# A change to a kernel

A Trainium2 kernel in raw Bass. Each change is traced through the code before it is run; then its result is given, and at the end why.

## The inputs

From the reference program:

~~~python
D_MODEL = 1024
BATCH = 1
SEQ = 256
DEPTH = 1
DEC_BATCH = 8
DEC_SEQ = 4
PAST_LEN = 2048
PAGE_SIZE = 128
D_PLE = 256
MIX_A = D_MODEL // 2
MIX_B = D_MODEL - MIX_A
H_A = 4
DV_A = MIX_A // H_A
DK_A = DV_A // 2
H_B = 4
DV_B = MIX_B // H_B
DK_B = DV_B
N_EXPERTS = 32
TOP_K = 4
D_FF = D_MODEL
SWIGLU_LIMIT = 7.0
SWIGLU_ALPHA = 1.702
CHUNK = 64
EXPERT_BLOCK = 128
LN_EPS = 1e-5
NORM_EPS = 1e-6
LB_FLOOR = 1e-20
DEEPNORM_ALPHA = (2 * DEPTH) ** 0.25
DEEPNORM_BETA = (8 * DEPTH) ** -0.25
SPLIT_SIZES = (H_A * DK_A, H_A * DK_A, MIX_A, MIX_A, H_A, H_A, H_B * DK_B, H_B * DK_B, MIX_B, MIX_B)
N_IN = sum(SPLIT_SIZES)
SPLIT_POINTS = tuple(int(s) for s in np.cumsum(SPLIT_SIZES)[:-1])
kernel_name = 'mlstm_hgrn2_moe_deepnorm_step'
~~~

The reference program's inputs, by name, type and shape:

~~~text
x_prompt: float32 [1, 256, 1024]
x_sample: float32 [8, 4, 1024]
state_mlstm_C: float32 [1, 8, 4, 64, 128]
state_mlstm_n: float32 [1, 8, 4, 64]
state_mlstm_m: float32 [1, 8, 4]
state_hgrn_S: float32 [1, 8, 4, 128, 128]
p_prompt: float32 [1, 1, 256, 256]
p_sample: float32 [1, 8, 4, 256]
ln_in_g: float32 [1024]
ln_in_b: float32 [1024]
w_in: float32 [1, 1024, 3592]
mlstm_ig_bias: float32 [1, 4]
mlstm_fg_bias: float32 [1, 4]
mlstm_norm_g: float32 [1, 512]
hgrn_lb_logits: float32 [1, 512]
hgrn_norm_g: float32 [1, 512]
w_out: float32 [1, 1024, 1024]
ln1_g: float32 [1, 1024]
ln1_b: float32 [1, 1024]
w_router: float32 [1, 1024, 32]
b_router: float32 [1, 32]
w_gate: float32 [1, 32, 1024, 1024]
b_gate: float32 [1, 32, 1024]
w_up: float32 [1, 32, 1024, 1024]
b_up: float32 [1, 32, 1024]
w_down: float32 [1, 32, 1024, 1024]
b_down: float32 [1, 32, 1024]
w_ple_gate: float32 [1, 1024, 1024]
w_ple_proj: float32 [1, 256, 1024]
ln2_g: float32 [1, 1024]
ln2_b: float32 [1, 1024]
~~~

## The kernel

This version passes the check below. Parts that the changes do not touch are left out, as marked.

~~~python
from contextlib import ExitStack
import numpy as np
import concourse.bass as bass
from concourse import mybir
F32 = mybir.dt.float32
BF16 = mybir.dt.bfloat16
I32 = mybir.dt.int32
U32 = mybir.dt.uint32
U8 = mybir.dt.uint8
ALU = mybir.AluOpType
ACT = mybir.ActivationFunctionType
AX_X = mybir.AxisListType.X
P = 128
D = 1024
KT = D // P
NP, NSEQ, TS = 256, 8, 4
NS = NSEQ * TS
QW = D // 4
NT = NP + NS
TILES = [(0, P), (P, P), (NP, NS)]
H = 4
DKA, DV = 64, 128
NE, TOPK = 32, 4
DPLE = 256
BLK = 64
NPAIR = NE // 2
# ... lines 27 to 40 left out
LAST_UNITS, LAST_BANKS = (0, 2, 1, 3, 4), (6, 7, 4, 5, 0)
CB_BANKS = (6, 7, 6, 7, 6)
# ... lines 43 to 54 left out
LAST = NPAIR - 1
# ... lines 56 to 84 left out
    for n, half in enumerate(LEVELS):
# ... lines 86 to 98 left out
def trunk_step(nc, a, o):
# ... lines 100 to 106 left out
    def quarters(rows):
        return [rows[:, q * QW:(q + 1) * QW] for q in range(4)]
    p_src = [a["p_prompt"][0, 0, 0:P, :], a["p_prompt"][0, 0, P:NP, :],
             a["p_sample"].rearrange("l b t d -> (l b t) d")]
    y_dst = [o[0][0, 0:P, :], o[0][0, P:NP, :], o[1].rearrange("b t d -> (b t) d")]
    with ExitStack() as ctx:
# ... lines 113 to 131 left out
        S = Semaphores()
# ... lines 133 to 136 left out
        xs, xq = sb("xs", [P, 2, D]), sb("xq", [P, QW])
        lnq, ln_q = sb("lnq", [P, 4, 6]), sb("ln_q", [P, 2, QW])
# ... lines 139 to 144 left out
        gb_rows, gb, shift = sb("gb_rows", [2 * KT, P]), sb("gb", [P, 2 * KT]), sb("shift", [P, 4])
        mv = sb("mv", [P, 3, 4])
# ... lines 147 to 149 left out
        G = sb("G", [P, H, NT])
        KB, QB = sb("KB", [P, H, NT]), sb("QB", [P, H, NT])
        GB, OA = sb("GB", [P, H, NT]), sb("OA", [P, H, NT])
        QK = sb("QK", [P, 4, NT])
        T = [sb("T0", [P, H, NT])]
        EM = sb("EM", [P, H, NT])
# ... lines 156 to 232 left out
        g_s = over("g_s", [P, D], "G", 20480, "EM")
# ... lines 234 to 243 left out
        ln2_g, ln2_b = ple_w
        ps = ctx.enter_context(nc.psum_tensor("ps", [P, 8, 512], F32))
# ... lines 246 to 302 left out
        def columns(i, half, bank):
            if i < 2:
                return [(ps[:, bank, :], slice(half * 512, (half + 1) * 512))]
            return [(ps[NS * q:NS * q + NS, bank, 0:256], slice(q * 256, (q + 1) * 256)) for q in (2 * half, 2 * half + 1)]
        def out_bank(i, half):
            return 2 * i + half if i < 2 else 4
        def first_xT(i, q):
            t0, r = TILES[i]
# ... lines 311 to 319 left out
        def _(sp):
            used = [0]
            for i in range(2):
                sp.dma_start(xs[:, i, :], x_src[i]).then_inc(S[f"x_in{i}"], 16)
            for q, x in enumerate(quarters(x_src[2])):
                sp.dma_start(xq[q * NS:(q + 1) * NS, :], x).then_inc(S["x_in2"], 16)
            sp.dma_start(cf[:, 0:CF_FIRST], a["const_f"][:, 0:CF_FIRST]).then_inc(S["ident_in"], 16)
            for n, v in enumerate(("ln_in_g", "ln_in_b")):
                sp.dma_start(gb_rows[n * KT:(n + 1) * KT, :], a[v].rearrange("(k p) -> k p", k=KT)).then_inc(S["ident_in"], 16)
            def unit_free(v):
                if v == 7:
                    return sp.wait_ge(S["slots_used"], PRE + 2)
                stage, r = divmod(v - NPLACE, 4)
                if r >= 2:
                    p, w = STAGES[stage]
                    return sp.wait_ge(S[("gate_mm", "up_mm", "y_mm")[w]], 4 * (p + 1))
                sp.wait_ge(S["slots_used"], PRE + 3 + 2 * stage + r)
            def unit_load(v):
                p, w = STAGES[v // 4]
                sp.dma_start(place_at(place_of(v)).rearrange("p k n -> p (k n)"),
                             w_four[w][2 * p + v % 2, v % 4 // 2]).then_inc(unit_sem(v), 16)
            def ring_load(src, split):
                n, s = used[0], used[0] % RING
                if n >= RING:
                    sp.wait_ge(S["slots_used"], n - RING + 1)
                dst = ring[:, s, :].rearrange("p (k n) -> p k n", k=2) if split else ring[:, s, :]
                sp.dma_start(dst, src).then_inc(slot_full[s], 16)
                used[0] += 1
            for n, c0 in enumerate(W_GROUPS):
                if n == 1:
                    sp.dma_start(cf[:, CF_FIRST:], a["const_f"][:, CF_FIRST:]).then_inc(S["const_in"], 16)
                    for v, dst in (("ln_in_g", ln_g), ("ln_in_b", ln_b)):
                        sp.dma_start(dst[:, :], a[v].partition_broadcast(P)).then_inc(S["ln1_in"], 16)
# ... lines 353 to 356 left out
            for q in range(2):
                sp.wait_ge(S["slots_used"], 26 + 2 * q)
                sp.dma_start(ring[:, 2 * q:2 * q + 2, :].rearrange("p k n -> p (k n)"), w_two[0][q, 0]).then_inc(slot_full[0], 16)
            sp.wait_ge(S["c_out"], 16 * H)
            sp.dma_start(two[0][:, :, :].rearrange("p k n -> p (k n)"), w_two[0][0, 1]).then_inc(two_full[0], 16)
            for n in range(2):
                sp.wait_ge(S[f"s_out{n}"], 16)
            unit_load(2)
            sp.wait_ge(S["slots_used"], 32)
            unit_load(3)
            sp.wait_ge(S["slots_used"], PRE)
            unit_load(4)
            sp.wait_ge(S["out_mm"], 6)
            sp.dma_start(two[1][:, :, :].rearrange("p k n -> p (k n)"), w_two[0][1, 1]).then_inc(two_full[1], 16)
            sp.wait_ge(S["x_norm"], 6)
            sp.wait_ge(S["router_mm"], 2)
            unit_load(5)
            sp.wait_ge(S["st_mm"], 3)
# ... lines 375 to 380 left out
            for half in range(2):
                for q in range(2):
                    v = 4 * len(STAGES) - 2 + q
                    sem = unit_sem(v) if half == 0 else slot_full[1 + q]
                    sp.dma_start(place_at(place_of(v))[:, 2 * half:2 * half + 2, :].rearrange("p k n -> p (k n)"),
                                 w_two[2][2 * LAST + q, 2 + half]).then_inc(sem, 16)
            def extra_weights(j, e):
                for i, (w, k, q) in enumerate((w, k, q) for w in range(3) for k in range(2) for q in range(2)):
                    v = NPAIR * UNITS_PER + i
                    if i < NPLACE:
                        sp.wait_ge(S["y_mm"], j * 4 + 4 * NPAIR)
                    else:
                        stage, r = divmod(i - NPLACE, 4)
                        if r >= 2:
                            sp.wait_ge(S["gate_mm"], j * 4 + (4 * NPAIR + 4))
                        else:
                            sp.wait_ge(S["slots_used"], j * 6 + (PRE + 3 + 2 * (len(STAGES) + stage) + r))
                    sp.dma_start(place_at(place_of(v)).rearrange("p k n -> p (k n)"),
                                 w_four[w][bass.ds(e[q], 1), k, :, :].rearrange("e p n -> p (e n)")
                                 ).then_inc(unit_sem(v), 16)
            sp.wait_ge(S["pos_ok"], 1)
            extra = sp.value_load(n_exti[0:1, 0:1], min_val=0, max_val=NXP)
            with sp.If(extra > 0):
                with sp.Fori(0, NXP) as j:
                    with sp.If(extra > j):
# ... lines 406 to 418 stand in the diff
            pool.wait_ge(S["ident_in"], 48)
            with nc.allow_non_contiguous_dma(reason="small vectors laid out by partition"):
                pool.dma_start(lb[:, 0, :], a["hgrn_lb_logits"][0].rearrange("(h d) -> d h", d=P)).then_inc(S["vec_in"], 16)
                pool.dma_start(gains[:, 0, :], a["mlstm_norm_g"][0].rearrange("(h d) -> d h", d=P)).then_inc(S["vec_in"], 16)
                pool.dma_start(gains[:, 1, :], a["hgrn_norm_g"][0].rearrange("(h d) -> d h", d=P)).then_inc(S["vec_in"], 16)
                pool.dma_start(r_bias[:, 0:1], a["mlstm_ig_bias"].rearrange("l h -> h l")).then_inc(S["vec_in"], 16)
                pool.dma_start(r_bias[:, 1:2], a["mlstm_fg_bias"].rearrange("l h -> h l")).then_inc(S["vec_in"], 16)
                pool.dma_start(m0[:, 1:1 + NSEQ], a["state_mlstm_m"][0].rearrange("b h -> h b")).then_inc(S["vec_in"], 16)
                pool.dma_start(w_if[:, :, :], w_in[:, :, IF_COL:IF_COL + 2 * H]).then_inc(S["vec_in"], 16)
                pool.wait_ge(S["ln_var"], 1)
                for n, name in enumerate(("b_gate", "b_up")):
                    pool.dma_start(view(T[n], 0, D)[0:NE, :], a[name][0]).then_inc(S["early_in"], 16)
                pool.dma_start(flat(T[3]), a["const_m"]).then_inc(S["early_in"], 16)
                for i, (_, r) in enumerate(TILES):
# ... lines 433 to 495 left out
            for q in range(2):
                pool.wait_ge(S["part_ok"], q + 1)
                out = rests[:, 0, :]
                nc.gpsimd.tensor_tensor(out, out if q else x1[:, 0, :], xb[:, 0, q, :], ALU.subtract).then_inc(S["rest_ok"], 1)
# ... lines 500 to 515 left out
            for n in range(KT + DPLE // P):
                if n == 1:
                    pool.wait_ge(S["bias_mm"], 5)
                if n >= 2:
                    pool.wait_ge(S["ple_mm"], 5 * (n - 1))
                pool.dma_start(ple_w[n % 2][:, :], w_pg[n] if n < KT else w_pp[n - KT]).then_inc(S[f"ple_w_in{n % 2}"], 16)
            pool.wait_ge(S["ple_mm"], 5 * (KT + 1))
            for q in range(2):
# ... lines 524 to 530 stand in the diff
            def slot_ready(n):
                pe.wait_ge(slot_full[n % RING], 16 * (n // RING + 1))
            pe.wait_ge(S["ident_in"], 48)
            def transpose_x(i, first, bank0, x):
                for q in range(2):
                    n = first + 2 * i + q
                    if first:
                        pe.wait_ge(S["xT_ok"], n - 1)
# ... lines 539 to 548 left out
            for i in range(3):
                pe.wait_ge(S["x_norm"], i + 1)
                transpose_x(i, 0, FIRST_BANKS[i], tokens(i))
            pe.wait_ge(S["xT_ok"], 6)
            def project(c, group, j):
                bank = c % 2
# ... lines 555 to 558 left out
                if group is None:
                    pe.wait_ge(S["vec_in"], 16 * 7)
                    for k in range(KT):
                        lo = 64 * (k % 2)
                        mm(ps[lo:lo + H, bank, 0:NT], w_if[:, k, 0:H], xT[:, k, :], start=k < 2, stop=k >= KT - 2)
                        last = mm(ps[lo + 32:lo + 32 + H, bank, 0:NT], w_if[:, k, H:2 * H], xT[:, k, :],
# ... lines 565 to 567 left out
                for k in range(KT):
# ... lines 569 to 572 left out
                    last = mm(ps[:, bank, 0:NT], w, xT[:, k, :], start=k == 0, stop=k == KT - 1)
# ... lines 574 to 577 left out
                if j == 3:
                    pe.wait_ge(S["proj_mm"], c + 1)
                    pe.sem_inc(S["slots_used"], 1)
            def transpose_p():
                pe.wait_ge(S["early_in"], 16 * 6)
                for i, (t0, r) in enumerate(TILES):
# ... lines 584 to 604 left out
            def transpose_v(src, base, banks):
                for i, (t0, r) in enumerate(TILES):
# ... lines 607 to 614 left out
            def gate_columns():
                pe.wait_ge(S["state_in"], 16 * 6)
                pe.wait_ge(S["pT_ok"], 1)
                rows_s = slice(3 * NS, 3 * NS + NSEQ)
# ... lines 619 to 622 left out
                for i, (t0, r) in enumerate(TILES[0:2]):
                    for q, row in enumerate((0, 2, 1)):
# ... lines 625 to 627 left out
                for q, row in enumerate((0, 2, 1)):
# ... lines 629 to 689 left out
            def sample_states(first, last_unit):
                for n in range(first, last_unit):
                    if n >= 3:
                        pe.wait_ge(S["state_added"], n - 2)
                    bank = state_bank(n)
# ... lines 695 to 790 left out
            def project_out(i, half_way=None):
# ... lines 792 to 817 left out
                if i == 2:
                    pe.wait_ge(S["out_mm"], 6)
                    pe.sem_inc(S["slots_used"], 1)
# ... lines 821 to 851 left out
            def transpose_normed(i):
                pe.wait_ge(S["x_norm"], 4 + i)
# ... lines 854 to 898 left out
            def ple_product(n, u):
                i, halves = UNITS[u]
                t0, r = TILES[i]
                if u == 0:
# ... lines 903 to 905 left out
                    pe.wait_ge(S["cb_added"], 5 * (PLE_PAIR0 + n if n < KT else PLE_LAST))
# ... lines 907 to 924 left out
            def all_gates():
                pe.wait_ge(S["cb_added"], 5 * BIAS_PAIR)
# ... lines 927 to 966 left out
            def combine_unit(n, gt, bank=None):
                bank = CB_BANKS[n] if bank is None else bank
# ... lines 969 to 973 left out
                last.then_inc(S["cb_mm"], 1)
            def products(p, bank0, lhs, w, sel_p, after_k, done, halves_last=False):
# ... lines 976 to 988 left out
                for k in range(KT):
# ... lines 990 to 999 left out
                    elif k % 4 == 0:
                        for v in units:
                            if isinstance(p, int):
                                pe.wait_ge(unit_sem(v), unit_full(v))
                            else:
                                pe.wait_ge(unit_sem(v), (p - NPAIR) * 32 + unit_full(v))
# ... lines 1006 to 1022 left out
            def beside_gate(p, k):
# ... lines 1024 to 1041 left out
                elif 1 <= k <= 5:
# ... lines 1043 to 1056 left out
                    else:
                        pe.wait_ge(S["cb_added"], 5 * (p - 1) + n - 1)
                    combine_unit(n, GT[(p - 1) % 3])
            def later_rows(p, n):
                g = p // 2 + 1
                pe.wait_ge(S["OH_ok"], g + 1)
                if n < 2:
                    pe.wait_ge(S["cb_added"], 5 * p)
# ... lines 1065 to 1111 left out
            def beside_last_down(k):
                if 1 <= k <= 5:
                    if k == 1:
                        pe.wait_ge(S["ple_added"], 5 * (KT + 1))
                        pe.wait_ge(S["y_ok"], LAST)
                    else:
                        pe.wait_ge(S["cb_added"], 5 * (LAST - 1) + max(k - 2, 0))
                    combine_unit(k - 1, GT[(LAST - 1) % 3])
            pe.wait_ge(S["hTe_ok"], 2 * LAST)
            products(LAST - 1, 4, lambda k, q: hTe[:, k, 64 * q:64 * q + 64], 2, sel[(LAST - 1) % 2],
                     lambda k: last_h(k), S["y_mm"])
            pe.wait_ge(S["hTe_ok"], 2 * LAST + 2)
            products(LAST, 2, lambda k, q: hTe_last[:, k, 64 * q:64 * q + 64], 2, sel[LAST % 2],
                     beside_last_down, S["y_mm"], True)
            pe.wait_ge(S["cb_added"], 5 * LAST)
            pe.wait_ge(S["y_ok"], NPAIR)
# ... lines 1128 to 1132 left out
            with pe.If(extra > 0):
                with pe.Fori(0, NXP) as j:
                    with pe.If(extra > j):
                        p = j + NPAIR
                        pe.wait_ge(S["cb_added"], j * 5 + 5 * NPAIR)
                        pe.wait_ge(S["OH_ok"], j + (NPAIR // 2 + 1))
                        for n in range(2):
                            gather(4 * n, 4, 5 + n, 0, 128)
                        pe.wait_ge(S["GW_ok"], j + (NPAIR + 1))
                        gates_to_rows(7)
                        pe.wait_ge(S["xTe_ok"], j * 2 + (4 * GATHERS + 6))
                        pe.wait_ge(S["sel_ok"], j + (NPAIR + 1))
# ... lines 1145 to 1148 left out
                        pe.wait_ge(S["hTe_ok"], j * 2 + (2 * NPAIR + 2))
                        products(p, 4, lambda k, q: hTe[:, k, 64 * q:64 * q + 64], 2, sel[0], nothing, S["y_mm"])
                        pe.wait_ge(S["GT_ok"], j + (NPAIR + 1))
                        pe.wait_ge(S["y_ok"], j + (NPAIR + 1))
                        for n in range(5):
                            if n >= 2:
                                pe.wait_ge(S["cb_added"], j * 5 + (5 * NPAIR + n - 1))
# ... lines 1156 to 1158 left out
        def _(act):
            step = Steps(act, S["act_steps"])
            def f(out, in_, func, **kw):
                return nc.scalar.activation(out, in_, func, **kw)
            def norm_scale(i, n):
                act.wait_ge(S["ln_var"], n)
                f(mv[:, i, 2:3], mv[:, i, 1:2], ACT.Sqrt, bias=eps[:, 0:1]).then_inc(S["ln_std"], 1)
            def copy_quarters(g, b):
# ... lines 1167 to 1170 left out
                last.then_inc(S["ln_q_ok"], 1)
            def copy_xT(i, first, bank0):
                t0, r = TILES[i]
                for q in range(2):
# ... lines 1175 to 1180 left out
                    f(dst, src, ACT.Copy).then_inc(S["xT_ok"], 1)
            act.wait_ge(S["setup"], 1)
            f(sums[:, 0:1], eps[:, 0:1], ACT.Sqrt)
            def standardize(i):
                act.wait_ge(S["ln_fac"], i + 1)
                f(tokens(i), tokens(i), ACT.Identity, scale=mv[:, i, 3:4], bias=shift[:, i:i + 1]).then_inc(S["x_norm"], 1)
# ... lines 1187 to 1209 left out
            def decays(n):
# ... lines 1211 to 1213 left out
                f(w, w, ACT.Exp, scale=-1.0).then_inc(S["w_ok"], 1)
            for c, (buf, j) in enumerate(dest):
                act.wait_ge(S["proj_mm"], c + 1)
                if buf is None:
                    for row, lo in ((0, 0), (2, 64), (3, 96)):
                        step(f(rows[:, row, :], ps[lo:lo + H, c % 2, 0:NT], ACT.Copy))
                    f(rows[:, 1, :], ps[32:32 + H, c % 2, 0:NT], ACT.Copy).then_inc(S["proj_ok"], 1)
# ... lines 1221 to 1224 left out
                else:
                    f(buf[:, j, :], ps[:, c % 2, 0:NT], ACT.Copy,
                      scale=DKA ** -0.5 if buf is QK and j >= 2 else 1.0).then_inc(S["proj_ok"], 1)
# ... lines 1228 to 1234 left out
                if c == 4:
                    act.wait_ge(S["gates_by_dve"], 2)
                    f(T[0][:, :, :], G[:, :, :], ACT.Exp, scale=-1.0).then_inc(S["gates_by_act"], 1)
                    act.wait_ge(S["gates_by_dve"], 1)
                    f(lb[:, 1, :], lb[:, 1, :], ACT.Exp).then_inc(S["gates_by_act"], 1)
                if c == 7:
# ... lines 1241 to 1243 left out
                    f(pT[:, :, :], ps[:, 6:8, 0:NT], ACT.Copy).then_inc(S["pT_ok"], 1)
                    act.wait_ge(S["gates_by_dve"], 3)
                    f(G[:, :, :], G[:, :, :], ACT.Ln).then_inc(S["gates_by_act"], 1)
                if c == 9:
# ... lines 1248 to 1251 left out
                    f(rows[:, 2, :], rows[:, 2, :], ACT.Ln, bias=eps[0:H, 2:3]).then_inc(S["gates_by_act"], 1)
                if c == 11:
                    decays(2)
                if c == 12:
# ... lines 1256 to 1258 left out
                    f(rows[:, 1, :], rows[:, 3, :], ACT.Exp, scale=-1.0).then_inc(S["rows_ok"], 1)
# ... lines 1260 to 1274 left out
                if c == 22:
                    act.wait_ge(S["qk_mm"], 2)
                    f(KBq[:, :], ps[:, 3, 0:DV], ACT.Copy).then_inc(S["v_ok"], 1)
                    f(KAq[:, :], ps[:, 3, DV:DV + DKA], ACT.Copy, scale=colsq[:, 1:2]).then_inc(S["v_ok"], 1)
# ... lines 1279 to 1293 left out
                if c == 25:
                    act.wait_ge(S["ssA_ok"], 18)
                    f(fac[:, 9:18], sums[:, 9:18], ACT.Sqrt, scale=1.0 / DV, bias=eps[:, 1:2]).then_inc(S["root_ok"], 1)
            act.wait_ge(S["ssA_ok"], 18)
            def part(i, q):
                if q:
                    act.wait_ge(*((S["rest_ok"], q), (S["later_rest_ok"], 2 * q - 1), (S["later_rest_ok"], 2 * q))[i])
                else:
                    act.wait_ge(S["x_norm"], 4 + i)
                if i < 2:
                    f(xb[:, i, q, :], rests[:, i, :] if q else x1[:, i, :], ACT.Copy).then_inc(S["part_ok"], 1)
                else:
                    f(xbq[:, q, :], rest_q[:, :] if q else x1q[:, :], ACT.Copy).then_inc(S["partq_ok"], 1)
            def copy_sample_rows():
                for n in range(2):
                    act.wait_ge(S["row_mm"], n + 1)
                    f(xb_s[:, :].rearrange("r (k p) -> r k p", k=KT)[:, :, 64 * n:64 * n + 64],
                      by_step(ps[0:3 * NS, ROW_BANKS[n], :]), ACT.Copy).then_inc(S["part_ok"], 1)
            for h in range(H):
                f(T[0][:, h, 0:NP], G[:, h, 0:NP], ACT.Exp, scale=-1.0, bias=G[:, h, NP - 1:NP]).then_inc(S["kd_exp"], 1)
# ... lines 1314 to 1320 left out
            for i in range(2):
                f(KBt[:, i, :], ps[:, KEY_BANKS[i], :], ACT.Copy).then_inc(S["kbt_ok"], 1)
            def state_out(n):
                act.wait_ge(S["st_mm"], n + 1)
                if n == 0:
                    f(sp_s, ps[:, 5, :], ACT.Copy).then_inc(S["st_ok"], 1)
                elif n == 1:
                    f(cp_s, ps[:, 6, 0:2 * DV], ACT.Copy).then_inc(S["st_ok"], 1)
            def gates(i):
                r = TILES[i][1]
                act.wait_ge(S["top_ok"], i + 1)
                f(gate[0:r, i, :], top_v[0:r, i, 0:TOPK], ACT.Exp, bias=neg_v[0:r, i:i + 1],
# ... lines 1333 to 1347 left out
            def copy_rows(n, dst, src):
                act.wait_ge(S["rows_mm"], n + 1)
                f(dst, src.rearrange("p (k s) -> p k s", k=dst.shape[1]), ACT.Copy).then_inc(S["xTe_ok"], 1)
            def copy_gates(n, bank):
                act.wait_ge(S["gt_mm"], n + 1)
                f(GT[n % 3][:, :], ps[:, bank, 0:NT], ACT.Copy).then_inc(S["GT_ok"], 1)
            def swish(p):
                act.wait_ge(S["gl_ok"], p + 1)
                f(h_s[:, :], g_s[:, :], ACT.Sigmoid, scale=SWIGLU_ALPHA).then_inc(S["sg_ok"], 1)
            def copy_h(p, dst=hTe, bank0=0):
                for half in range(2):
                    act.wait_ge(S["ht_mm"], p * 2 + (half + 1))
                    f(dst[:, 4 * half:4 * half + 4, :], ps[:, bank0 + half, :].rearrange("p (j s) -> p j s", j=4),
                      ACT.Copy).then_inc(S["hTe_ok"], 1)
            def copy_y(p):
                act.wait_ge(S["y_mm"], p * 4 + 4)
                f(y_s[:, :], ps[:, 4:6, :].rearrange("p b n -> p (b n)"), ACT.Copy).then_inc(S["y_ok"], 1)
            for n in range(2):
                copy_rows(n, xTe0[:, 4 * n:4 * n + 4, 0:128], ps[:, ROW_BANKS[n], :])
            for p in range(NPAIR):
# ... lines 1368 to 1370 left out
                if 1 <= p < LAST:
                    copy_y(p - 1)
                    if p == PLE_LAST:
                        for i, (_, r) in enumerate(TILES):
# ... lines 1375 to 1382 left out
                if p == BIAS_PAIR:
                    act.wait_ge(S["pt_mm"], 2)
                    f(gates_T[:, :], ps[0:NE, 6, 0:NT], ACT.Copy).then_inc(S["pT_ok"], 1)
# ... lines 1386 to 1391 left out
                copy_h(p, *((hTe_last, 0) if p == LAST else (hTe, 4 if p == LAST - 1 else 0)))
                if p < GATHERS:
                    copy_gates(p + 2, 2)
                if PLE_PAIR0 - 1 <= p < PLE_PAIR0 - 1 + KT:
                    k = p - PLE_PAIR0 + 1
                    act.wait_ge(S["xr_mm"], k + 1)
                    f(xT2[k % 2][:, :], ps[:, 7, 0:NT], ACT.Copy).then_inc(S["xr_ok"], 1)
            copy_y(LAST - 1)
# ... lines 1400 to 1405 stand in the diff
                with act.Fori(0, NXP) as j:
                    with act.If(extra > j):
                        p = j + NPAIR
                        for n in range(2):
                            act.wait_ge(S["rows_mm"], j * 2 + (4 * GATHERS + 5 + n))
                            f(xTe0[:, 4 * n:4 * n + 4, 0:128], ps[:, 5 + n, :].rearrange("p (k s) -> p k s", k=4),
                              ACT.Copy).then_inc(S["xTe_ok"], 1)
                        act.wait_ge(S["gt_mm"], j + (NPAIR + 1))
                        f(GT[0][:, :], ps[:, 7, 0:NT], ACT.Copy).then_inc(S["GT_ok"], 1)
                        swish(p)
                        copy_h(p)
# ... lines 1417 to 1422 stand in the diff
            tt, ts, stt = nc.vector.tensor_tensor, nc.vector.tensor_scalar, nc.vector.scalar_tensor_tensor
            step(nc.vector.memset(eps[:, 0:1], LN_EPS))
            step(nc.vector.memset(eps[:, 1:2], NORM_EPS))
            nc.vector.memset(eps[:, 2:3], 1.0).then_inc(S["setup"], 1)
            def tile_stats(i, done=None):
                x = tokens(i)
                for q in range(2 if i < 2 else 1):
                    last = nc.vector.bn_stats(lns[:, i, q, :], x[:, q * 512:(q + 1) * 512] if i < 2 else x)
# ... lines 1431 to 1434 left out
            def norm_stats(i, n):
                if i == 2:
                    dve.wait_ge(S["lnq_mm"], n // 3)
                if n > 3:
                    dve.wait_ge(S["ln_std"], n - 3)
                stats = lns[:, i, :, :].rearrange("p q s -> p (q s)") if i < 2 else ps[:, STAT_BANK, 0:24]
                nc.vector.bn_aggr(mv[:, i, 0:2], stats).then_inc(S["ln_var"], 1)
            def norm_apply(i, n):
                x = tokens(i)
                dve.wait_ge(S["ln_var"], n)
                if i == 2:
                    dve.wait_ge(S["ln_q_ok"], n // 3)
                    g, b = ln_q[:, 0, :], ln_q[:, 1, :]
                else:
                    g, b = (ln_g[:, :], ln_b[:, :]) if n < 7 else (ln2_g[:, :], ln2_b[:, :])
                step(stt(x, x, mv[:, i, 0:1], g, ALU.subtract, ALU.mult))
                dve.wait_ge(S["ln_std"], n)
                step(nc.vector.reciprocal(mv[:, i, 3:4], mv[:, i, 2:3]))
                if 4 <= n < 6:
                    if n == 5:
                        dve.wait_ge(S["kbt_mm"], 1)
                    last = stt(x1[:, i, :].rearrange("r (k p) -> r k p", k=KT), by_step(x), mv[:, i, 3:4], by_step(b),
                               ALU.mult, ALU.add)
                else:
                    last = stt(x1q[:, :] if n == 6 else x, x, mv[:, i, 3:4], b, ALU.mult, ALU.add)
                last.then_inc(S["x_norm"], 1)
                dve.wait_ge(S["x_norm"], n)
            def norm(i, n):
# ... lines 1463 to 1466 left out
                norm_apply(i, n)
            def factors(i):
                dve.wait_ge(S["ln_std"], i + 1)
                step(nc.vector.reciprocal(mv[:, i, 3:4], mv[:, i, 2:3]))
                stt(shift[:, i:i + 1], mv[:, i, 0:1], -1.0, mv[:, i, 3:4], ALU.mult, ALU.mult).then_inc(S["ln_fac"], 1)
# ... lines 1472 to 1486 left out
            for i in range(3):
                dve.wait_ge(S["xt_mm"], 2 * i + 2)
                for k, dst, src in first_xT(i, 1):
                    last = ts(dst, src, gb[:, k:k + 1], gb[:, KT + k:KT + k + 1], ALU.mult, ALU.add)
# ... lines 1491 to 1509 left out
            for n in range(2):
                b, part = view(T[n], 0, D)[0:NE, :], view(T[3], 0, D)[0:NE, :]
                step(nc.vector.tensor_copy(bias3[0:NE, n, :], b))
                step(tt(part, b, bias3[0:NE, n, :], ALU.subtract))
                step(nc.vector.tensor_copy(sel2[0:NE, :], part))
                step(nc.vector.tensor_copy(bias3[NE:2 * NE, n, :], sel2[0:NE, :]))
                step(tt(part, part, sel2[0:NE, :], ALU.subtract))
                step(nc.vector.tensor_copy(bias3[2 * NE:3 * NE, n, :], part))
            dve.wait_ge(S["ln1_in"], 32)
            dve.wait_ge(S["ln_q_ok"], 1)
            for i in range(3):
                x, g, b = (tokens(i), ln_g[:, :], ln_b[:, :]) if i < 2 else (xq[:, :], ln_q[:, 0, :], ln_q[:, 1, :])
                step(tt(x, x, g, ALU.mult))
                step(tt(x, x, b, ALU.add))
            dve.sem_inc(S["setup"], 1)
            dve.wait_ge(S["vec_in"], 16 * 7)
            tt(lb[:, 1, :], lb[:, 0, :], lb[:, 0, :], ALU.subtract).then_inc(S["gates_by_dve"], 1)
# ... lines 1527 to 1539 left out
            dve.sem_inc(S["gates_by_dve"], 1)
# ... lines 1541 to 1550 left out
            def sub(n):
                if n < NLV - 1:
                    half = 1 << (n - 1)
                    if half <= 16:
# ... lines 1555 to 1557 left out
                        tt(w, g, g[:, :, half - 1:half].to_broadcast([P, nb, 2 * half]),
                           ALU.subtract).then_inc(S["sub_ok"], 1)
                    else:
# ... lines 1561 to 1564 left out
                        tt(w, g, g[:, :, :, half - 1:half].to_broadcast([P, H, nb, 2 * half]),
                           ALU.subtract).then_inc(S["sub_ok"], 1)
                else:
                    tt(T[n % 2][:, :, 0:NP], G[:, :, 0:NP], G[:, :, P - 1:P].to_broadcast([P, H, NP]),
                       ALU.subtract).then_inc(S["sub_ok"], 1)
# ... lines 1570 to 1603 left out
            def gate_rows():
# ... lines 1605 to 1608 left out
                stt(fl, fl, r_bias[:, 1:2], m, ALU.add, ALU.add).then_inc(S["gates_by_dve"], 1)
            def gate_rows2():
# ... lines 1611 to 1629 left out
                tt(r_int[:, NS:NS + NSEQ], bm[:, NP + TS - 1:NT:TS], mb, ALU.add).then_inc(S["gates_by_dve"], 1)
# ... lines 1631 to 1653 left out
            def score_decay(h):
# ... lines 1655 to 1657 left out
                ts(AAs[quarter(h), :], ps[quarter(h), 4 + h, NP:NT], colsq[quarter(h), 0:1], 0.0, ALU.add, ALU.min).then_inc(S["d_ok"], 1)
# ... lines 1659 to 1679 left out
            dve.sem_inc(S["decB_ok"], 1)
            gs = G[:, :, NP:NT].rearrange("p h (b t) -> p h b t", b=NSEQ)
            tt(kd_s[:, :, :].rearrange("p h (b t) -> p h b t", b=NSEQ),
               gs[:, :, :, TS - 1:TS].to_broadcast([P, H, NSEQ, TS]), gs, ALU.subtract).then_inc(S["qg_ok"], 1)
# ... lines 1684 to 1694 left out
            def denominators():
# ... lines 1696 to 1705 left out
                stt(fac[:, 0:9], sums[:, 0:9], 1.0 / DV, den2[:, :], ALU.mult, ALU.add).then_inc(S["gates_by_dve"], 1)
# ... lines 1707 to 1727 left out
            def state_add(n):
# ... lines 1729 to 1731 left out
                tt(old, old, ps[:, state_bank(n), :].rearrange("p (b v) -> p b v", b=4), ALU.add).then_inc(S["state_added"], 1)
# ... lines 1733 to 1756 left out
            def mixer_residual(i):
                if i == 2:
                    dve.wait_ge(S["out_mm"], 6)
                    stt(xq[:, :], xq[:, :], ALPHA, ps[:, 4, 0:QW], ALU.mult, ALU.add).then_inc(S["r1_ok"], 2)
                else:
                    for half in range(2):
                        dve.wait_ge(S["out_mm"], 2 * i + half + 1)
                        for new, c in columns(i, half, out_bank(i, half)):
                            stt(xs[:, i, c], xs[:, i, c], ALPHA, new, ALU.mult, ALU.add).then_inc(S["r1_ok"], 1)
# ... lines 1766 to 1776 left out
            def rest_of(i, q):
                if i == 1:
                    dve.wait_ge(S["part_ok"], 3 + q + 1)
                    tt(rests[:, 1, :], rests[:, 1, :] if q else x1[:, 1, :], xb[:, 1, q, :], ALU.subtract).then_inc(S["later_rest_ok"], 1)
                else:
                    dve.wait_ge(S["partq_ok"], q + 1)
                    tt(rest_q[:, :], rest_q[:, :] if q else x1q[:, :], xbq[:, q, :], ALU.subtract).then_inc(S["later_rest_ok"], 1)
            def top_experts(i):
                dve.wait_ge(S["router_mm"], i + 1)
                tt(logit[:, :], ps[:, ROUTE_BANKS[i], 0:NE], br[:, :], ALU.add).then_inc(S["logits_ok"], 1)
# ... lines 1787 to 1790 left out
            def chosen(i):
                step(tt(oneh[:, i, :, :], iota.unsqueeze(1).to_broadcast([P, TOPK, NE]),
                        top_f[:, i, 0:TOPK].unsqueeze(2).to_broadcast([P, TOPK, NE]), ALU.is_equal))
                nc.vector.tensor_reduce(pick[:, i, :], oneh[:, i, :, :].rearrange("p k e -> p e k"),
                                        axis=AX_X, op=ALU.add).then_inc(S["pick_ok"], 1)
# ... lines 1796 to 1831 left out
            def add_shares(p):
                for n in range(5):
                    dve.wait_ge(S["cb_mm"], p * 5 + (n + 1))
# ... lines 1835 to 1837 left out
                    tt(x, x, ps[:, CB_BANKS[n], 0:512 if i < 2 else QW], ALU.add).then_inc(S["cb_added"], 1)
            def gate_half(p):
                dve.wait_ge(S["gate_mm"], p * 4 + 4)
                ts(g_s[:, :], ps[:, 0:2, :].rearrange("p b n -> p (b n)"), LIMIT, None, ALU.min).then_inc(S["gl_ok"], 1)
                dve.wait_ge(S["sg_ok"], p + 1)
                tt(g_s[:, :], g_s[:, :], h_s[:, :], ALU.mult).then_inc(S["gs_ok"], 1)
            def up_half(p):
                dve.wait_ge(S["gs_ok"], p + 1)
                for half in range(2):
# ... lines 1847 to 1850 left out
                    if isinstance(p, int) and p == LAST and half == 0:
                        dve.wait_ge(S["ht_mm"], 2 * LAST)
                    stt(by_row(y_s[:, :])[:, 64 * half:64 * half + 64, :], h_s[:, c].rearrange("r (p k) -> r p k", k=KT), 1.0,
                        g_s[:, c].rearrange("r (p k) -> r p k", k=KT), ALU.add, ALU.mult).then_inc(S["h_ok"], 1)
            def ple_take(n):
                for u, (i, halves) in enumerate(UNITS):
# ... lines 1857 to 1859 left out
                    c = slice(halves[0] * 512, halves[0] * 512 + 512) if i < 2 else slice(0, QW)
                    new, sum_ = ps[:, 6 + u % 2, 0:512 if i < 2 else QW], embeds(i)[:, c]
                    if n == 0:
                        last = nc.vector.tensor_copy(sum_, new)
                    else:
                        last = tt(sum_, sum_, new, ALU.mult if n == KT else ALU.add)
                    last.then_inc(S["ple_added"], 1)
            def add_biases():
                for n, (i, halves) in enumerate(UNITS):
                    dve.wait_ge(S["bias_mm"], n + 1)
                    x = xs[:, i, halves[0] * 512:halves[0] * 512 + 512] if i < 2 else xq[:, :]
                    tt(x, x, ps[:, 6 + n % 2, 0:512 if i < 2 else QW], ALU.add).then_inc(S["bias_added"], 1)
            def add_embeds():
                dve.wait_ge(S["ple_added"], 5 * (KT + 1))
                for i, (_, r) in enumerate(TILES):
                    step(tt(tokens(i), tokens(i), embeds(i), ALU.add))
# ... lines 1876 to 1878 left out
            for i, (_, r) in enumerate(TILES):
# ... lines 1880 to 1883 left out
            tt(n_old, n_old, ps[3 * NS:3 * NS + NSEQ, 3, H * DKA:2 * H * DKA], ALU.add).then_inc(S["n_ok"], 1)
            dve.wait_ge(S["gate_exp"], 3)
            for i, (_, r) in enumerate(TILES):
                step(nc.vector.reciprocal(gsum[0:r, i:i + 1], gsum[0:r, i:i + 1]))
                step(ts(gate[0:r, i, :], gate[0:r, i, :], gsum[0:r, i:i + 1], None, ALU.mult))
            for i in range(3):
                sel4 = ext[:, 0:TOPK, :]
                step(tt(sel4, oneh[:, i, :, :], gate[:, i, :].unsqueeze(2).to_broadcast([P, TOPK, NE]), ALU.mult))
                step(nc.vector.tensor_reduce(gate_of[:, i, 0:NE], sel4.rearrange("p k e -> p e k"), axis=AX_X, op=ALU.add))
            gate_matrix(0)
            step(ts(ex[:, 0, :], ex[:, 3, :], float(CHUNKS[0]), None, ALU.is_gt))
            for c in CHUNKS[1:]:
                step(stt(ex[:, 0, :], ex[:, 3, :], float(c), ex[:, 0, :], ALU.is_gt, ALU.add))
            step(nc.vector.tensor_tensor_scan(ex[:, 1, :], ones[:, 0:NE], ex[:, 0, :], 0.0, ALU.mult, ALU.add))
            step(tt(ext[:, :, :], ex[:, 1, :].unsqueeze(1).to_broadcast([P, NEXTRA, NE]),
                    iota[:, 0:NEXTRA].unsqueeze(2).to_broadcast([P, NEXTRA, NE]), ALU.is_le))
            step(nc.vector.tensor_reduce(blk_e[:, NE:NBLK], ext[:, :, :], axis=AX_X, op=ALU.add))
# ... lines 1901 to 1905 left out
            step(nc.vector.tensor_reduce(ext[:, 2, 0:1], ext[:, 1, 0:NXP], axis=AX_X, op=ALU.add))
            nc.vector.tensor_copy(n_exti[:, :], ext[:, 2, 0:1]).then_inc(S["pos_ok"], 1)
            for i, (_, r) in enumerate(TILES):
                if i < 2:
                    step(ts(xs[:, i, :].rearrange("r (p k) -> r p k", k=KT), by_row(x1[:, i, :]), ALPHA, None, ALU.mult))
                else:
                    step(ts(xq[:, :], x1q[:, :], ALPHA, None, ALU.mult))
            for p in range(NPAIR):
# ... lines 1914 to 1920 left out
                elif p < LAST:
# ... lines 1922 to 1928 left out
                if p == LAST - 1:
                    dve.wait_ge(S["y_mm"], 4 * p)
                    selector(LAST, sel[LAST % 2])
# ... lines 1932 to 1942 left out
                if 1 <= p < LAST - 1:
# ... lines 1944 to 1946 left out
                    add_biases()
                if PLE_PAIR0 <= p < PLE_PAIR0 + KT:
                    ple_take(p - PLE_PAIR0)
            add_shares(LAST - 1)
            dve.wait_ge(S["y_mm"], 4 * LAST + 4)
            nc.vector.tensor_copy(y_s[:, 512:D], ps[:, 3, :]).then_inc(S["y_half"], 1)
            for m, (n, bank) in enumerate(zip(LAST_UNITS, LAST_BANKS)):
# ... lines 1954 to 1960 stand in the diff
            with dve.If(extra > 0):
                with dve.Fori(0, NXP) as j:
                    with dve.If(extra > j):
                        dve.wait_ge(S["cb_added"], j * 5 + 5 * NPAIR)
                        for q in range(2):
                            e = dve.value_load(blk_ci[0:1, bass.ds(j * 2 + (NE + q), 1)], min_val=0, max_val=NE)
                            ts(row_of[:, :, bass.ds(e, 1)], row_of[:, :, bass.ds(e, 1)], -float(BLK), None,
                               ALU.add).then_inc(S["row_moved"], 1)
# ... lines 1969 to 1978 left out
                        dve.wait_ge(S["GW_ok"], j + (NPAIR + 1))
                        dve.sem_inc(S["OH_ok"], 1)
# ... lines 1981 to 1983 left out
                        gate_half(j + NPAIR)
                        up_half(j + NPAIR)
                        add_shares(j + NPAIR)
                dve.wait_ge(S["cb_added"], extra * 5 + 5 * NPAIR)
                for i in range(3):
                    tile_stats(i, lambda last: last.then_inc(S["stats_anew"], 1))
                dve.wait_ge(S["stats_anew"], 5)
                spread_stats()
                dve.wait_ge(S["lnq_mm"], 4)
# ... lines 1993 to 2000 stand in the diff
        "w_up", "b_up", "w_down", "b_down", "w_ple_gate", "w_ple_proj", "ln2_g", "ln2_b"]
_OUTS = [(1, 256, 1024), (8, 4, 1024), (1, 1, 4, 64, 128), (1, 1, 4, 64), (1, 1, 4), (1, 1, 4, 128, 128),
         (1, 8, 4, 64, 128), (1, 8, 4, 64), (1, 8, 4), (1, 8, 4, 128, 128)]
def kernel(**inputs):
    import numpy as _np
    import concourse.bacc as _bacc
    from concourse import mybir as _mybir
# ... lines 2008 to 2015 left out
    outs = [nc.dram_tensor(f"out_{n}", shape, _mybir.dt.float32, kind="ExternalOutput").ap()
            for n, shape in enumerate(_OUTS)]
# ... lines 2018 to 2020 left out
~~~

## The check

Each version is built for the chip and then run in the instruction-level simulator with its race detector on. The run must end, and the outputs must be finite and agree with the reference within bounds. A version can fail by a data race, a semaphore race, a deadlock, NaN or inf, wrong values, a read of memory that it has not written, or a refusal by the build. The simulator fills memory that was never written with NaN and refuses most reads of bytes that still belong to an earlier tile.

## Change 1, to the kernel above

~~~diff
--- before.py
+++ after.py
@@ -406,13 +406,13 @@
                         e = [sp.value_load(blk_ei[0:1, bass.ds(j * 2 + (NE + q), 1)], min_val=0, max_val=NE - 1)
                              for q in range(2)]
                         extra_weights(j, e)
-            for i, (_, r) in enumerate(TILES):
-                sp.wait_ge(S["x_norm"], 7 + i)
-                if i < 2:
-                    sp.dma_start(y_dst[i], xs[:, i, :]).then_inc(S["y_out"], 16)
-                else:
-                    for q, y in enumerate(quarters(y_dst[2])):
-                        sp.dma_start(y, xq[q * NS:(q + 1) * NS, :]).then_inc(S["y_out"], 16)
+            sp.wait_ge(S["x_norm"], 7)
+            sp.dma_start(y_dst[0], xs[:, 0, :]).then_inc(S["y_out"], 16)
+            sp.wait_ge(S["x_norm"], 8)
+            for q, y in enumerate(quarters(y_dst[2])):
+                sp.dma_start(y, xq[q * NS:(q + 1) * NS, :]).then_inc(S["y_out"], 16)
+            sp.wait_ge(S["half_normed"], 2)
+            sp.dma_start(y_dst[1], xs[:, 1, :]).then_inc(S["y_out"], 16)
             sp.wait_ge(S["y_out"], 16 * 6)
         @block.gpsimd
         def _(pool):
@@ -524,7 +524,16 @@
                 pool.wait_ge(slot_full[1 + q], 64)
             pool.dma_start(ln2_g[:, :], a["ln2_g"][0].partition_broadcast(P)).then_inc(S["ln3_in"], 16)
             pool.dma_start(ln2_b[:, :], a["ln2_b"][0].partition_broadcast(P)).then_inc(S["ln3_in"], 16)
+            for m in (1, 3):
+                c = slice(m // 2 * 512, m // 2 * 512 + 512)
+                pool.wait_ge(S["cb_added"], 5 * LAST)
+                pool.wait_ge(S["share_out"], m // 2 + 1)
+                nc.gpsimd.tensor_tensor(xs[:, 1, c], xs[:, 1, c], g_s[:, c], ALU.add).then_inc(S["pool_added"], 1)
             pool.wait_ge(S["ln3_in"], 32)
+            pool.wait_ge(S["scaled"], 1)
+            nc.gpsimd.tensor_tensor(xs[:, 1, 512:D], xs[:, 1, 512:D], ln2_g[:, 512:D], ALU.mult).then_inc(S["pool_added"], 1)
+            pool.wait_ge(S["pool_added"], 3)
+            nc.gpsimd.tensor_tensor(xs[:, 1, 512:D], xs[:, 1, 512:D], ln2_b[:, 512:D], ALU.add).then_inc(S["half_normed"], 1)
         @block.tensor
         def _(pe):
             mm = nc.tensor.matmul
@@ -1400,6 +1409,10 @@
             act.wait_ge(S["cb_mm"], 5 * LAST)
             act.wait_ge(S["y_mm"], 4 * LAST + 2)
             f(y_s[:, 0:512], ps[:, 2, :], ACT.Copy).then_inc(S["y_ok"], 1)
+            act.wait_ge(S["gs_ok"], NPAIR)
+            for m in (1, 3):
+                act.wait_ge(S["cb_mm"], 5 * LAST + m + 1)
+                f(g_s[:, m // 2 * 512:m // 2 * 512 + 512], ps[:, LAST_BANKS[m], :], ACT.Copy).then_inc(S["share_out"], 1)
             act.wait_ge(S["ln3_in"], 32)
             copy_quarters(ln2_g, ln2_b)
             with act.If(extra > 0):
@@ -1417,6 +1430,8 @@
                         copy_y(p)
             for i in range(3):
                 norm_scale(i, 7 + i)
+            act.wait_ge(S["ln_fac"], 4)
+            f(xs[:, 1, :], xs[:, 1, :], ACT.Identity, scale=mv[:, 1, 3:4], bias=shift[:, 1:2]).then_inc(S["scaled"], 1)
         @block.vector
         def _(dve):
             step = Steps(dve, S["dve_steps"])
@@ -1954,7 +1969,11 @@
                 dve.wait_ge(S["cb_mm"], 5 * LAST + m + 1)
                 i, half = n // 2, n % 2
                 x = xs[:, i, half * 512:half * 512 + 512] if i < 2 else xq[:, :]
-                tt(x, x, ps[:, bank, 0:512 if i < 2 else QW], ALU.add).then_inc(S["cb_added"], 1)
+                if i == 1:
+                    dve.wait_ge(S["pool_added"], half + 1)
+                    dve.sem_inc(S["cb_added"], 1)
+                else:
+                    tt(x, x, ps[:, bank, 0:512 if i < 2 else QW], ALU.add).then_inc(S["cb_added"], 1)
                 dve.wait_ge(S["cb_added"], 5 * LAST + m + 1)
                 step(nc.vector.bn_stats(lns[:, i, half, :], x))
             spread_stats()
@@ -1993,8 +2012,20 @@
             dve.wait_ge(S["ln3_in"], 32)
             for i in range(3):
                 norm_stats(i, 7 + i)
-            for i in range(3):
-                norm_apply(i, 7 + i)
+            dve.wait_ge(S["ln_var"], 9)
+            for i in (1, 0, 2):
+                dve.wait_ge(S["ln_std"], 7 + i)
+                step(nc.vector.reciprocal(mv[:, i, 3:4], mv[:, i, 2:3]))
+                if i == 1:
+                    stt(shift[:, 1:2], mv[:, 1, 0:1], -1.0, mv[:, 1, 3:4], ALU.mult, ALU.mult).then_inc(S["ln_fac"], 1)
+            dve.wait_ge(S["ln_q_ok"], 3)
+            for i in (0, 2):
+                x, g, b = (xs[:, 0, :], ln2_g[:, :], ln2_b[:, :]) if i == 0 else (xq[:, :], ln_q[:, 0, :], ln_q[:, 1, :])
+                step(stt(x, x, mv[:, i, 0:1], g, ALU.subtract, ALU.mult))
+                stt(x, x, mv[:, i, 3:4], b, ALU.mult, ALU.add).then_inc(S["x_norm"], 1)
+            dve.wait_ge(S["scaled"], 1)
+            step(tt(xs[:, 1, 0:512], xs[:, 1, 0:512], ln2_g[:, 0:512], ALU.mult))
+            tt(xs[:, 1, 0:512], xs[:, 1, 0:512], ln2_b[:, 0:512], ALU.add).then_inc(S["half_normed"], 1)
 _INS = ["x_prompt", "x_sample", "state_mlstm_C", "state_mlstm_n", "state_mlstm_m", "state_hgrn_S", "p_prompt",
         "p_sample", "ln_in_g", "ln_in_b", "w_in", "mlstm_ig_bias", "mlstm_fg_bias", "mlstm_norm_g",
         "hgrn_lb_logits", "hgrn_norm_g", "w_out", "ln1_g", "ln1_b", "w_router", "b_router", "w_gate", "b_gate",
~~~

### Trace

1. The hunks in order.
 - SP tail: tile 0 is stored at `x_norm` 7, the four quarters of `xq` at 8, tile 1 at `half_normed` 2. `y_out` still ends at 16*6.
 - Pool tail: two adds `xs[:, 1, c] += g_s[:, c]` (`share_out` in, `pool_added` out), then a multiply and an add on `xs[:, 1, 512:D]` with `ln2_g`, `ln2_b` (`scaled` in, `pool_added` 3, `half_normed`).
 - ACT, before `copy_quarters`: PSUM banks `LAST_BANKS[1]`, `LAST_BANKS[3]` are copied into halves of `g_s`.
 - ACT tail: in-place Identity on `xs[:, 1, :]` after `ln_fac` 4.
 - DVE last shares: for i == 1 the add becomes a wait on `pool_added` plus `sem_inc` of `cb_added`.
 - DVE tail: reciprocals in order 1, 0, 2, a `shift` column, then tiles 0 and 2 whole and tile 1's left half.

2. SP counts. Does `y_out` still reach 96? One store, four stores, one store: six times 16 = 96. `x_norm` stands at 6 before the tail (three from `standardize`, three from norms 4 to 6). The new DVE loop over `(0, 2)` adds 7 for `xs[:, 0, :]` and 8 for `xq`. The `step` on tile 2's first stt lies between the two increments, so value 7 means tile 0. The waits match the stores.

3. Index mapping of the last shares. `LAST_UNITS = (0, 2, 1, 3, 4)`, `LAST_BANKS = (6, 7, 4, 5, 0)`.
 - m=0: unit 0, tile 0, half 0, bank 6.
 - m=1: unit 2, tile 1, half 0, bank 7.
 - m=2: unit 1, tile 0, half 1, bank 4.
 - m=3: unit 3, tile 1, half 1, bank 5.
 - m=4: unit 4, tile 2, bank 0.

 ACT uses columns `m // 2 * 512`: 0 for m=1 and 512 for m=3. Pool uses the same expression. DVE waits for `half + 1`: 1 at m=1, 2 at m=3. With `share_out` at `m // 2 + 1` = 1 and 2, the three engines agree on halves and counts.

4. May ACT overwrite `g_s`? Its last readers are the stt lines of `up_half(LAST)` on DVE, which run after `gs_ok` NPAIR, so that wait alone does not cover them. ACT also waits `cb_mm` 5*LAST + 2. PE issues those combines after `pe.wait_ge(S["cb_added"], 5 * LAST)`, and that value comes from `add_shares(LAST - 1)`, which DVE issues after the whole pair loop. The Trainium skill says that VectorE's queue is strict FIFO and that a semaphore increment attached to an engine instruction fires on its completion, so the reads precede. The order comes from `cb_mm`.

5. `g_s` lies over older buffers (`over("g_s", [P, D], "G", 20480, "EM")`). Could the late write hit live data? Anything alive since before pair 15 would already be destroyed by `gate_half(LAST)`. Data first written after that gate and needed after the combine: `y_s` (written by an stt that still reads `g_s`, so a separate buffer), and ln2 in `ple_w`, which is in use during earlier pairs' gates. `hTe_last` is consumed by the last products, which precede the combines on PE. No live overlap follows.

6. PSUM banks. While ACT reads bank 7, DVE may read 6 and PE may write 4, 5 or 0; while ACT reads 5, DVE may read 4 and PE write 0. Could a later matmul write 5 or 7 too early? The extra path writes banks 5, 6 and 7 after `pe.wait_ge(S["cb_added"], j * 5 + 5 * NPAIR)`. The fourth of those last five increments is DVE's `sem_inc` after `pool_added` 2, which follows both ACT copies. No two engines meet in a bank. An ACT read from PSUM into SBUF is a legal operand pair, and Pool touches SBUF only.

7. Pool's add: what precedes its read of `xs[:, 1, c]`? The previous writer is `add_shares(LAST - 1)`, closed by Pool's wait on `cb_added` 5*LAST. DVE's `bn_stats` of the half comes after `pool_added`. The bare `sem_inc` is a sequencer operation, which the Trainium skill warns can fire before earlier engine work ends. Here the data is Pool's and its completion has been waited for; m=0's add was waited through `cb_added` 5*LAST + 1. At m=1 the value goes to +2, at m=3 to +4, and the following wait is exact.

8. Is there a cycle among the engines? DVE at m=1 needs Pool, which needs ACT's `share_out`, which needs `cb_mm` 5*LAST + 2. PE needs `y_ok` NPAIR, from ACT's copy of `y_s[:, 0:512]`, issued before the new ACT waits. The upper half's `y_half` is issued by DVE before its m loop. PE's five banks are distinct, and nothing printed makes its second combine wait on m=0's add; lines 1128 to 1132 are left out. Pool's earlier waits on `slot_full[1 + q]` 64 and `ple_mm` concern weights and products needed before the last combine. No cycle shows.

9. With extra blocks: DVE's `gate_half` rewrites `g_s` after `pool_added` 2, so Pool's reads are done. `stats_anew` is waited before the new norm, and `copy_quarters` remains before ACT's `If`, so `ln_q_ok` 3 arrives on both paths.

10. DVE tail. Each `norm_stats(i, 7 + i)` writes mean and variance; `ln_var` 9 confirms them. For i=1 `ln_std` 8 is waited, then i=0 and i=2 wait 7 and 9; ACT's three Sqrts do not depend on these. The reciprocal is followed by `step`, which orders it before the stt that reads `mv[:, 1, 3:4]`. `shift` = -mean × rstd. Is `ln_fac` 4 right? `factors` adds one per tile, three in all as `standardize`'s waits of 1 to 3 indicate, so the new increment is the fourth.

11. ACT Identity gives x·rstd − mean·rstd in place. The same operand form stands in `standardize`. The statistics reads of tile 1 precede `ln_fac` 4 through their steps or `stats_anew`. Meanwhile DVE writes only `xs[:, 0, :]`, `xq` and `mv[:, i, 3:4]` for i=0 and i=2. Disjoint bytes.

12. The two halves afterwards. Pool and DVE both wait `scaled` 1. Pool handles 512:D, DVE 0:512. Pool's second operation waits `pool_added` 3, two earlier increments plus the multiply, so the read-after-write is explicit. DVE uses `step`. `ln3_in` 32 is awaited by both before `ln2_g`/`ln2_b` are read. `half_normed` has two producers; can one meet SP's wait of 2? Each adds exactly one, so 2 requires both.

13. New names: `share_out`, `pool_added`, `scaled`, `half_normed` come through `S[...]`. The class's body is left out, so its naming rule cannot be read. No buffer grows. The arithmetic (add share, standardise, times gain, plus bias) equals the old form up to rounding.

14. Weighing: no fault was found. The riskiest access is ACT's reuse of `g_s` under `up_half`'s reads. It is closed by `act.wait_ge(S["cb_mm"], 5 * LAST + m + 1)` through PE's wait on `cb_added` 5*LAST. The remaining doubt is the unseen semaphore class and the combine lines. The forecast is that the version passes.

Verdict before the run: it passes the check (chance of passing: 87 in 100).

### Result

The version passed the check. It also gave the right result on a Trainium2 chip.

## Why change 1 passed

A near version was refused by the build:

~~~text
ValueError: I-874 (InstTensorTensor): ins[1], tensor 'ps', is in PSUM, which the Pool engine (nc.gpsimd) cannot read or write, and the compiler refuses it. Issue this instruction on nc.vector or nc.scalar, or give it a tensor in SBUF
  line 2045, in kernel: trunk_step(nc, aps, outs)
  line 417, in trunk_step: @block.gpsimd
  line 531, in _: nc.gpsimd.tensor_tensor(xs[:, 1, c], xs[:, 1, c], ps[:, LAST_BANKS[m], :], ALU.add).then_inc(S["pool_added"], 1)
~~~

From that version to this one:

~~~diff
--- before.py
+++ after.py
@@ -528,6 +528,6 @@
                 c = slice(m // 2 * 512, m // 2 * 512 + 512)
                 pool.wait_ge(S["cb_added"], 5 * LAST)
-                pool.wait_ge(S["cb_mm"], 5 * LAST + m + 1)
-                nc.gpsimd.tensor_tensor(xs[:, 1, c], xs[:, 1, c], ps[:, LAST_BANKS[m], :], ALU.add).then_inc(S["pool_added"], 1)
+                pool.wait_ge(S["share_out"], m // 2 + 1)
+                nc.gpsimd.tensor_tensor(xs[:, 1, c], xs[:, 1, c], g_s[:, c], ALU.add).then_inc(S["pool_added"], 1)
             pool.wait_ge(S["ln3_in"], 32)
             pool.wait_ge(S["scaled"], 1)
@@ -1410,4 +1410,8 @@
             act.wait_ge(S["y_mm"], 4 * LAST + 2)
             f(y_s[:, 0:512], ps[:, 2, :], ACT.Copy).then_inc(S["y_ok"], 1)
+            act.wait_ge(S["gs_ok"], NPAIR)
+            for m in (1, 3):
+                act.wait_ge(S["cb_mm"], 5 * LAST + m + 1)
+                f(g_s[:, m // 2 * 512:m // 2 * 512 + 512], ps[:, LAST_BANKS[m], :], ACT.Copy).then_inc(S["share_out"], 1)
             act.wait_ge(S["ln3_in"], 32)
             copy_quarters(ln2_g, ln2_b)
~~~

The easiest place to break was moving tile 1's last shares to Pool, because the combine products land in PSUM banks 7 and 5 (`LAST_BANKS[1]` and `LAST_BANKS[3]`).

The near version gave Pool `ps[:, LAST_BANKS[m], :]` directly as its second input. The build refused I-874: `ins[1], tensor 'ps', is in PSUM, which the Pool engine (nc.gpsimd) cannot read or write`. The Trainium skill's page on PSUM states the same rule, so message and page agree.

In this version ACT, which may read PSUM, runs `f(g_s[:, m // 2 * 512:m // 2 * 512 + 512], ps[:, LAST_BANKS[m], :], ACT.Copy)` after `cb_mm` reaches `5 * LAST + m + 1`. Pool then reads `g_s[:, c]` in SBUF after `share_out` reaches `m // 2 + 1`, which is 1 for m=1 and 2 for m=3.

Routing through `g_s` adds a hazard: `up_half(LAST)` reads that buffer on DVE. `gs_ok` at NPAIR precedes those reads and does not cover them. The `cb_mm` wait does, through PE's `pe.wait_ge(S["cb_added"], 5 * LAST)` and DVE's `add_shares(LAST - 1)`, which follows the pair loop. The calls of `up_half` inside that loop are in left-out lines.

The trace in hindsight. The forecast was right. Step 6 decided it: "An ACT read from PSUM into SBUF is a legal operand pair, and Pool touches SBUF only" is the point on which the near version was refused. Step 4 closed the hazard that the copy into `g_s` brings in.

Recounted: `y_out` is 1 + 4 + 1 = 6 stores, so 96; `ln_std` is awaited at 8, 7, 9; `half_normed` gets one increment from each of Pool and DVE.

Step 5 rested on the unprinted body of `over`, step 8 on the left-out combine lines, step 13 on the unprinted semaphore class. The pass settles the last for the build, and shows no deadlock or reported race on the path run. Whether the extra-block path of step 9 was run is not shown.

To carry over. When an add that reads matmul results is moved to Pool, check that its operand is first copied from PSUM to SBUF by ACT or VectorE. Then check that the copy waits for the last reader of the SBUF buffer it reuses.
